# A change to a kernel

A Trainium2 kernel in raw Bass. Each change is traced through the code before it is run; then its result is given, and at the end why.

## The inputs

From the reference program:

~~~python
D_MODEL = 1024
BATCH = 1
SEQ = 512
DEPTH = 2
HEAD_DIM = 64
N_HEADS_A = 8
N_HEADS_B = 8
N_HEADS_C = 8
WIDTH_A = N_HEADS_A * HEAD_DIM
WIDTH_B = N_HEADS_B * HEAD_DIM
WIDTH_C = N_HEADS_C * HEAD_DIM
WIDTH_D = D_MODEL // 2
POOL_WINDOWS = (2, 4, 8, 16)
N_POOL_GROUPS = len(POOL_WINDOWS)
POOL_GROUP_DIM = WIDTH_D // N_POOL_GROUPS
CHUNK = 128
Q_BLOCK = 128
PLE_DIM = 256
N_EXPERT_GROUPS = 4
EXPERTS_PER_GROUP = 4
N_EXPERTS = N_EXPERT_GROUPS * EXPERTS_PER_GROUP
TOP_K_INNER = 2
D_EXPERT = 256
RMS_EPS = 1e-6
N_EVEN = (DEPTH + 1) // 2
N_ODD = DEPTH // 2
EVEN_IN = 2 * WIDTH_A + 3 * WIDTH_B
ODD_IN = 3 * WIDTH_C + N_HEADS_C + WIDTH_D
kernel_name = "hybrid_sgu_stickbreak_fox_pool_hmoe"
_drawn_inputs = setup_inputs
def setup_inputs(seed: int = 0) -> dict:
    key = jax.random.key(seed)
    ks = iter(jax.random.split(key, 32))
    nrm = lambda shape, scale: jax.random.normal(next(ks), shape, jnp.float32) * scale
    gain = lambda shape: 1.0 + 0.02 * jax.random.normal(next(ks), shape, jnp.float32)
    return {
        "x": nrm((BATCH, SEQ, D_MODEL), 1.0),
        "p": nrm((DEPTH, BATCH, SEQ, PLE_DIM), 1.0),
        "norm_mix": gain((DEPTH, D_MODEL)),
        "norm_ffn": gain((DEPTH, D_MODEL)),
        "even_w_in": nrm((N_EVEN, D_MODEL, EVEN_IN), D_MODEL ** -0.5),
        "sgu_w": nrm((N_EVEN, N_HEADS_A, CHUNK, CHUNK), CHUNK ** -0.5),
        "sgu_b": gain((N_EVEN, N_HEADS_A, CHUNK)),
        "sgu_norm": gain((N_EVEN, N_HEADS_A, HEAD_DIM)),
        "even_w_out": nrm((N_EVEN, WIDTH_A + WIDTH_B, D_MODEL), (WIDTH_A + WIDTH_B) ** -0.5),
        "odd_w_in": nrm((N_ODD, D_MODEL, ODD_IN), D_MODEL ** -0.5),
        "forget_bias": jax.random.uniform(next(ks), (N_ODD, N_HEADS_C), jnp.float32, 1.0, 4.0),
        "q_norm": gain((N_ODD, HEAD_DIM)),
        "k_norm": gain((N_ODD, HEAD_DIM)),
        "pool_w": nrm((N_ODD, N_POOL_GROUPS, POOL_GROUP_DIM, POOL_GROUP_DIM), POOL_GROUP_DIM ** -0.5),
        "pool_scale": 1.0 + 0.1 * jax.random.normal(next(ks), (N_ODD, WIDTH_D), jnp.float32),
        "odd_w_out": nrm((N_ODD, WIDTH_C + WIDTH_D, D_MODEL), (WIDTH_C + WIDTH_D) ** -0.5),
        "router_group_w": nrm((DEPTH, D_MODEL, N_EXPERT_GROUPS), D_MODEL ** -0.5),
        "router_group_b": nrm((DEPTH, N_EXPERT_GROUPS), 0.01),
        "router_expert_w": nrm((DEPTH, D_MODEL, N_EXPERTS), D_MODEL ** -0.5),
        "router_expert_b": nrm((DEPTH, N_EXPERTS), 0.01),
        "expert_w_gate": nrm((DEPTH, N_EXPERTS, D_MODEL, D_EXPERT), D_MODEL ** -0.5),
        "expert_w_up": nrm((DEPTH, N_EXPERTS, D_MODEL, D_EXPERT), D_MODEL ** -0.5),
        "expert_w_down": nrm((DEPTH, N_EXPERTS, D_EXPERT, D_MODEL), D_EXPERT ** -0.5),
        "ple_w_proj": nrm((DEPTH, PLE_DIM, D_MODEL), PLE_DIM ** -0.5),
        "ple_norm": gain((DEPTH, D_MODEL)),
        "ple_w_gate": nrm((DEPTH, D_MODEL, D_MODEL), D_MODEL ** -0.5),
    }
def setup_inputs(seed=0):
    import zlib
    import numpy as np
    out = dict(_drawn_inputs(seed))
    spreads = {}
    factors = {'sgu_b': 2.971,
     'sgu_norm': 4.409,
     'q_norm': 8.0,
     'k_norm': 8.0,
     'router_group_b': 22.626,
     'router_expert_b': 9.736,
     'ple_norm': 3.772,
     'norm_ffn': 3.391,
     'pool_scale': 3.436}
    for name, (base, spread) in spreads.items():
        noise = np.random.default_rng([zlib.crc32(name.encode()), seed]).standard_normal(out[name].shape)
        drawn = base * np.exp(spread * noise) if base else spread * noise
        out[name] = __import__('jax').numpy.asarray(drawn.astype(out[name].dtype))
    for name, factor in factors.items():
        out[name] = (out[name] * factor).astype(out[name].dtype)
    return out
~~~

## The kernel

This version passes the check below. Parts that the changes do not touch are left out, as marked.

~~~python
from contextlib import ExitStack
import numpy as np
import concourse.bass as bass
from concourse import mybir
F32 = mybir.dt.float32
F32R = mybir.dt.float32r
BF16 = mybir.dt.bfloat16
I32 = mybir.dt.int32
ALU = mybir.AluOpType
ACT = mybir.ActivationFunctionType
AX = mybir.AxisListType.X
P = 128
D = 1024
S = 512
MT = S // P
KD = D // P
HD = 64
NH = 8
W = NH * HD
DEPTH = 2
PLE = 256
KP = PLE // P
NE = 16
NG = 4
EG = NE // NG
DE = 256
OV = 7
OVT = OV + OV % 2
TILES = NE + OVT
EPS = 1e-6
SCALE = HD ** -0.5
NEG = -1e30
WINDOWS = (2, 4, 8, 16)
BW = P + 16
SMALL = 48
def constants():
    i = np.arange(P)
    ident = np.eye(P, dtype=np.float32)
    strict = np.where(i[None, :] >= i[:, None], NEG, 0.0)
    causal = np.where(i[None, :] > i[:, None], NEG, 0.0)
    before = (i[:, None] < i[None, :]).astype(np.float32)
# ... lines 42 to 62 left out
def trunk(nc, a, out):
    ctx = ExitStack()
    with ctx:
        def sb(name, shape, dt=F32):
            return ctx.enter_context(nc.sbuf_tensor(name, shape, dt))
        def sem(name):
            return ctx.enter_context(nc.semaphore(name))
        def sems(name, n=DEPTH):
            return [sem(f"{name}{i}") for i in range(n)]
        bank = [ctx.enter_context(nc.psum_tensor(f"bank{i}", [P, 512], F32)) for i in range(8)]
        h = sb("h", [P, MT, D])
        def at_(name, offset, shape, dt=F32):
            return nc.alloc_sbuf_tensor_at(name, shape, dt, offset=arena + offset)
        arena = nc.sbuf_base
        sb("arena", [P, 16 * 1024])
        KB = 1024
        xT = at_("xT", 0, [P, KD, S])
        xh = at_("xh", 0, [P, KD, S], F32R)
# ... lines 81 to 84 left out
        xl = at_("xl", 16 * KB, [P, KD, S], F32R)
        wh = at_("wh", 32 * KB, [P, 4, 2, 512], F32R)
        wl = at_("wl", 48 * KB, [P, 4, 2, 512], F32R)
# ... lines 88 to 135 left out
        ident, upto, ones, tril = (cf[:, i, :] for i in range(4))
        identb, strictb, causalb, beforeb, onesb = (cbf[:, i, :] for i in range(5))
        rows = lambda x: x.rearrange("p (m n) -> p m n", m=MT)
        VA, Q = rows(R1[:, 0:MT * W]), rows(R1[:, MT * W:])
        K, V = rows(R2[:, 0:MT * W]), rows(R2[:, MT * W:])
        U = y[:, :, 0:W]
        E = rows(R1[:, :])
# ... lines 143 to 156 left out
        def part(*shape):
            n = int(np.prod(shape))
            at[0] += n
            x = routing[:, at[0] - n:at[0]]
            names = " ".join(f"d{i}" for i in range(len(shape)))
            return x.rearrange(f"p ({names}) -> p {names}", **{f"d{i}": k for i, k in enumerate(shape)})
# ... lines 163 to 181 left out
        xg = nc.dram_tensor("xg", [TILES * P, D], F32, kind="Internal").ap()
        yg = nc.dram_tensor("yg", [TILES * P, D], F32, kind="Internal").ap()
        s_cbf, s_selin = sem("s_cbf"), sem("s_selin")
        s_grow, s_gT, s_gcol, s_sgin, s_wf = sem("s_grow"), sem("s_gT"), sem("s_gcol"), sem("s_sgin"), sem("s_wf")
        s_hi, s_lo, s_un = sem("s_hi"), sem("s_lo"), sem("s_un")
# ... lines 187 to 190 left out
        s_ss, s_rr = sem("s_ss"), sem("s_rr")
        s_t, s_tD, s_tA = sem("s_t"), sem("s_tD"), sem("s_tA")
        s_m, s_mD, s_mA = sem("s_m"), sem("s_mD"), sem("s_mA")
        s_z, s_pr, s_w, s_pt, s_ptv, s_o, s_ov = (sems(n) for n in ("s_z", "s_pr", "s_w", "s_pt", "s_ptv", "s_o", "s_ov"))
        s_qn, s_hs, s_hr = sems("s_qn"), sems("s_hs"), sems("s_hr")
# ... lines 196 to 199 left out
        s_third = sem("s_third")
        s_xh, s_ehi, s_elo, s_eun = (sems(n) for n in ("s_xh", "s_ehi", "s_elo", "s_eun"))
        s_lgx = sem("s_lgx")
        s_oh, s_wn = sems("s_oh"), sem("s_wn")
        s_pl, s_plv, s_pm, s_ph = sem("s_pl"), sem("s_plv"), sem("s_pm"), sem("s_ph")
        s_xn, s_lg = sems("s_xn"), sems("s_lg")
        s_lgv, s_ex, s_sel, s_rank, s_pos = (sem(n) for n in ("s_lgv", "s_ex", "s_sel", "s_rank", "s_pos"))
        s_sc, s_xl, s_gu, s_wd = sems("s_sc"), [sems(f"s_xl{l}_", 2) for l in range(2)], [sems(f"s_gu{l}_", 2) for l in range(2)], [sems(f"s_wd{l}_", 2) for l in range(2)]
        s_tx, s_xv, s_g, s_sil, s_act, s_at, s_atv = (sems(n) for n in ("s_tx", "s_xv", "s_g", "s_sil", "s_act", "s_at", "s_atv"))
        s_dn, s_yD, s_yA, s_st = sems("s_dn"), sems("s_yD"), sems("s_yA"), [sems(f"s_st{l}_", 2) for l in range(2)]
        s_ovi, s_end = sem("s_ovi"), sem("s_end")
        s_gam = [sems(f"s_ga{j}_", MT) for j in range(2)]
        s_cmb, s_e, s_pse, s_gt, s_h = sems("s_cmb"), sem("s_e"), sems("s_pse"), sems("s_gt"), sems("s_h")
        s_dve, s_act_, s_pool = sem("s_dve"), sem("s_actchain"), sem("s_poolchain")
        s_out = sem("s_out")
        def cols(w, c, k=KD):
            return w[:, c * 512:(c + 1) * 512].rearrange("(k p) n -> p k n", p=P)
        wi, wo = a["even_w_in"][0], a["even_w_out"][0]
        oi, oo = a["odd_w_in"][0], a["odd_w_out"][0]
        XD0 = 3 * W + NH
        chunks = [cols(wi, c) for c in (2, 3, 4, 1, 0)] + [cols(wo, 0), cols(wo, 1)]
        first = [0]
        ffn = []
        for l in range(DEPTH):
            ffn.append(len(chunks))
            chunks += [None, cols(a["ple_w_gate"][l], 0), cols(a["ple_w_gate"][l], 1)]
            if l == 0:
                first.append(len(chunks))
                chunks += [cols(oi, 0), cols(oi, 1), cols(oi, 2), oi[:, XD0:XD0 + W].rearrange("(k p) n -> p k n", p=P)]
                chunks += [cols(oo, 0), cols(oo, 1)]
        NIN = [5, 4]
        def chunk_ready(engine, c):
            engine.wait_ge(s_ring[c % 2], 16 * ((c + 1) // 2))
        TM, TF, TY, TP, TQ = range(5)
        GI, GO, GE, GG = range(4)
        SM, SF, SE, SP_ = range(4)
        before_t, before_tm, before_m, before_mD, before_mA = {}, {}, {}, {}, {}
        nt = ntm = nm = nD = nA = 0
        for l in range(DEPTH):
            for which, steps, both in ((TM, KD, 1), (TQ, 8, 0), (TY, [4, 0][l], 1), (TF, KD, 0), (TP, KD, 1)):
                before_t[l, which], before_tm[l, which] = nt, ntm
                nt += steps
                ntm += steps if both else steps // 2
            for which, groups, byD, byA in ((GI, MT * NIN[l], [6, 8][l], [14, 8][l]),
                                            (GO, 2 * MT, 2 * MT, 0), (GE, 2 * MT, 0, 2 * MT), (GG, 2 * MT, 0, 0)):
                before_m[l, which], before_mD[l, which], before_mA[l, which] = nm, nD, nA
                nm, nD, nA = nm + groups, nD + byD, nA + byA
        def turn_bank(l, which, j):
            return bank[5 if which == TY else (j + 4) % 8 if (l, which) == (0, TQ) else j][:, :]
        def steps_turned(l, which, n):
            return before_t[l, which] + n
        def steps_moved(l, which, n):
            return before_tm[l, which] + n
        def groups_done(l, which, n):
            return before_m[l, which] + n
        def movedD(l, which, n):
            return before_mD[l, which] + n
        def movedA(l, which, n):
            return before_mA[l, which] + n
        def by_vector(l, c, m):
            return m % 2 == 0 and not (l == 0 and c >= 3)
        def in_moved(l, c):
            n = sum(by_vector(l, k, m) for k in range(c) for m in range(MT))
            return movedD(l, GI, n), movedA(l, GI, MT * c - n)
        last_group = []
        for l in range(DEPTH):
            last_group += [groups_done(l, GI, MT * (j + 1)) for j in range(NIN[l])]
            last_group += [groups_done(l, which, n * MT) for which, n in ((GO, 1), (GO, 2), (GE, 2), (GG, 1), (GG, 2))]
        split = [c for c in range(len(chunks)) if chunks[c] is not None]
        def unit(c, j):
            return 4 * split.index(c) + j
        def weights(l, v, n):
            third = y[:, 0, W:] if l == 0 else attS[:, 0, 0:512]
            return attB[:, v % 3, 0:n] if v % 3 < 2 else third[:, 0:n]
        def place(e, p, i):
            if isinstance(e, int) and e < 4:
                return e, 1
            return p, i
        def place_down(e, p, i):
            if isinstance(e, int) and e < 3:
                return e, 1
            return 1 - p, i + p
        def gate_up_at(l, b):
            return gu[:, b, :, :] if b < 2 else ring[:, (ffn[l] + 1) % 2, :, :] if b == 2 else y[:, :, :].rearrange("p m (k n) -> p (m k) n", n=512)
        def gate_up_low_at(l, b):
            return glo[:, b, :, :] if b < 2 else ring_low[:, (ffn[l] + 1) % 2, :, :] if b == 2 else y_low[:, :, :]
        def down_at(l, b):
            return wd[:, b, :, :] if b < 2 else ring[:, ffn[l] % 2, 4:8, :].rearrange("p (f n) c -> p f (n c)", f=DE // P)
        def raw(c, j):
            return ring[:, c % 2, 2 * j:2 * j + 2, :]
        block = ctx.enter_context(nc.Block())
        @block.sync
        def _(sp):
            def chunk(c):
                if c >= 2 and c - 2 in split:
                    sp.wait_ge(s_lo, unit(c - 2, 3) + 1)
                elif c >= 2:
                    sp.wait_ge(s_m, last_group[c - 2])
                if chunks[c] is None:
                    l = ffn.index(c)
                    sp.dma_start(ring[:, c % 2, 0:2 * KP, :].rearrange("p (k n) c -> p k (n c)", k=KP),
                                 a["ple_w_proj"][l].rearrange("(k p) n -> p k n", p=P)).then_inc(s_ring[c % 2], 16)
                else:
                    sp.dma_start(ring[:, c % 2, :, :], chunks[c]).then_inc(s_ring[c % 2], 16)
            def load_gu(l, e, p):
                sp.dma_start(gu[:, p, :, 0:DE], a["expert_w_gate"][l, e].rearrange("(k p) f -> p k f", p=P)).then_inc(s_gu[l][p], 16)
                sp.dma_start(gu[:, p, :, DE:], a["expert_w_up"][l, e].rearrange("(k p) f -> p k f", p=P)).then_inc(s_gu[l][p], 16)
            def load_wd(l, e, p):
                sp.dma_start(wd[:, p, :, :], a["expert_w_down"][l, e].rearrange("(k p) n -> p k n", p=P)).then_inc(s_wd[l][p], 16)
            def zero(t0, t1):
                sp.dma_start(xg[t0 * P:t1 * P, :].rearrange("(t p) d -> p t d", p=P),
                             zeros.unsqueeze(1).to_broadcast([P, t1 - t0, D])).then_inc(s_xgz, 16)
# ... lines 312 to 320 left out
            for l in range(DEPTH):
# ... lines 322 to 331 left out
                if l == 0:
                    sp.wait_ge(s_t, steps_turned(0, TY, 4))
                sp.wait_ge(s_ov[l], NH // 2)
                sp.wait_ge(*((s_pm, 4) if l == 0 else (s_pl, 4)))
# ... lines 336 to 338 left out
                chunk(ffn[l])
                sp.wait_ge(s_lo, unit(ffn[l] - 1, 3) + 1)
                for half, name in enumerate(("expert_w_gate", "expert_w_up")):
                    sp.dma_start(gate_up_at(l, 2)[:, :, half * DE:(half + 1) * DE], a[name][l, 2].rearrange("(k p) f -> p k f", p=P))\
                        .then_inc(s_third, 16)
                sp.dma_start(down_at(l, 2), a["expert_w_down"][l, 2].rearrange("(k p) n -> p k n", p=P)).then_inc(s_third, 16)
                sp.wait_ge(s_m, last_group[ffn[l] - 1])
                for e in range(2):
                    load_gu(l, e, e)
# ... lines 348 to 351 left out
                def load_rows(t, p):
                    sp.wait_ge(s_tx[l], 2 * (t - 1))
                    sp.dma_start(xs[p], xg.rearrange("(t p) d -> t p d", p=P)[bass.ds(t, 1), :, :].rearrange("t p d -> p (t d)"))\
                        .then_inc(s_xl[l][p], 16)
                def load(t, p, expert):
                    load_rows(t, p)
                    sp.wait_ge(s_g[l], t - 1)
                    sp.dma_start(gu[:, p, :, 0:DE], a["expert_w_gate"][l, bass.ds(expert, 1)].rearrange("e (k p) f -> p (e k) f", p=P))\
                        .then_inc(s_gu[l][p], 16)
                    sp.dma_start(gu[:, p, :, DE:], a["expert_w_up"][l, bass.ds(expert, 1)].rearrange("e (k p) f -> p (e k) f", p=P))\
                        .then_inc(s_gu[l][p], 16)
# ... lines 363 to 382 left out
                chunk(ffn[l] + 1)
                sp.wait_ge(s_cmb[l], MT)
                chunk(ffn[l] + 2)
                if l == 0:
# ... lines 387 to 392 left out
        def _(sc):
            A = nc.scalar
            chain = [0]
            def link(ins):
                chain[0] += 1
                ins.then_inc(s_act_, 1)
                sc.wait_ge(s_act_, chain[0])
            sc.dma_start(cf[:, :, :], a["c_f"]).then_inc(s_ident, 16)
            for rows_, src in ((slice(0, 16), a["norm_mix"].rearrange("l (k p) -> (l k) p", p=P)),
                               (slice(16, 32), a["norm_ffn"].rearrange("l (k p) -> (l k) p", p=P)),
                               (slice(32, 40), a["sgu_b"][0]),
                               (slice(40, 44), a["pool_scale"][0].rearrange("(g p) -> g p", p=P))):
                sc.dma_start(grow[rows_, :], src).then_inc(s_grow, 16)
            for b, name in enumerate(("q_norm", "k_norm")):
                sc.dma_start(grow[44 + b:45 + b, :].rearrange("p (a d) -> p a d", a=2),
                             a[name].unsqueeze(1).to_broadcast([1, 2, HD])).then_inc(s_grow, 16)
            sc.dma_start(sgw, a["sgu_w"][0].rearrange("h t s -> t h s")).then_inc(s_sgin, 16)
            def load_constants():
                with nc.allow_non_contiguous_dma(reason="narrow weights"):
                    for dst, src in ((small[:, :], a["c_small"]),
# ... lines 413 to 422 left out
                                     (mixg[:, :], a["sgu_norm"][0].rearrange("h d -> (h d)").partition_broadcast(P))):
                        sc.dma_start(dst, src).then_inc(s_const, 16)
            def high(c, j):
                if c == 0:
                    sc.wait_ge(s_in[j], 32)
                elif j == 0:
                    chunk_ready(sc, c)
                q = split.index(c)
                if q and j < 3:
                    sc.wait_ge(s_un, 3 * (q - 1) + j + 1)
                elif q:
                    sc.wait_ge(s_m, last_group[split[q - 1]])
                A.copy(wh[:, j, :, :], raw(c, j)).then_inc(s_hi, 1)
            def highs(c):
                for j in range(4):
                    high(c, j)
            def turn_high(l, which, steps, put):
                for j in steps:
                    sc.wait_ge(s_t, steps_turned(l, which, j + 1))
                    put(j).then_inc(s_tA, 1)
            def stat(l, which, src, dst):
                done = MT * (4 * l + which) + dst
                if done:
                    sc.wait_ge(s_ss, done)
                A.activation(junk, src, ACT.Square, accum_out=ss[:, l, which, dst:dst + 1]).then_inc(s_ss, 1)
            def turn(l, which, n, put):
                for j in range(1, n, 2):
                    sc.wait_ge(s_t, steps_turned(l, which, j + 1))
                    put(j).then_inc(s_tA, 1)
            def output(g):
                c, m = g // MT, g % MT
                sc.dma_start(out[0, m * P:(m + 1) * P, c * 512:(c + 1) * 512], h[:, m, c * 512:(c + 1) * 512]).then_inc(s_out, 16)
            for l in range(DEPTH):
# ... lines 456 to 473 left out
                for c in range(NIN[l] + 1):
                    if l == 0 and c == 3:
                        sc.wait_ge(s_const, 16 * 12)
                        A.copy(wfh[:, :, :], wf[:, :, :]).then_inc(s_wf, 1)
                    if c and c < NIN[l]:
                        highs(first[l] + c)
# ... lines 480 to 487 left out
                    for m in range(MT):
                        if not by_vector(l, k, m):
                            sc.wait_ge(s_m, groups_done(l, GI, MT * k + m + 1))
                            x = dst[k][:, m, :]
                            b = bank[4 * (k % 2) + m][:, :]
# ... lines 493 to 507 left out
                for v in range(4 * NH + 5):
# ... lines 509 to 522 left out
                    if 3 <= v < 4 * NH + 3:
                        u = v - 3
                        n = (u % 4 + 1) * P
                        sc.wait_ge(s_pt[l], u + 1)
                        A.copy(attP[:, u % 2, 0:n], bank[2 + u % 2][:, 0:n]).then_inc(s_ptv[l], 1)
                    if l == 0 and v % 8 == 6 and v <= 30:
                        j = (v - 6) // 8
                        sc.wait_ge(s_t, steps_turned(0, TY, j + 1))
                        A.copy(xh[:, j, :], turn_bank(0, TY, j)).then_inc(s_tA, 1)
                    if l == 1 and v >= 7 and v % 8 == 7:
                        g = (v - 7) // 8
                        sc.wait_ge(s_pm, 4 + g + 1)
                        A.mul(xh[:, 4 + g, :], bank[5][:, :], pscale(g)).then_inc(s_ph, 1)
                    if v >= 12 and v % 8 == 4:
                        pair = (v - 12) // 8
                        sc.wait_ge(s_o[l], pair + 1)
                        A.copy(xh[:, [4, 0][l] + pair, :], bank[6 + pair % 2][:, :]).then_inc(s_oh[l], 1)
                highs(ffn[l] - 1)
                turn(l, TF, KD, lambda j: A.mul(xT[:, j, :], turn_bank(l, TF, j), gffn(l, j)))
# ... lines 542 to 545 left out
                for k in range(KP):
                    A.copy(pT[:, k, :], bank[6 + k][:, :]).then_inc(s_pse[l], 1)
                for g in range(2 * MT):
                    m, c = g // 2, g % 2
                    if g == 2:
                        sc.wait_ge(s_lgv, l + 1)
                        A.activation(exps[:, 1, :, :], exps[:, 0, :, :], ACT.Exp).then_inc(s_ex, 1)
                    sc.wait_ge(s_m, groups_done(l, GE, g + 1))
                    A.copy(E[:, m, c * 512:(c + 1) * 512], bank[2 + g % 4][:, :]).then_inc(s_mA, 1)
                    if c:
                        sc.wait_ge(s_mA, movedA(l, GE, g + 1))
                        stat(l, SE, E[:, m, :], m)
                def silu(e):
                    sc.wait_ge(s_g[l], e + 1)
                    A.activation(sil, bank[2][:, 0:DE], ACT.Silu).then_inc(s_sil[l], 1)
                def rows_high(e):
                    for b in range(2):
                        sc.wait_ge(s_tx[l], 2 * e + b + 1)
                        A.copy(xgh[:, 4 * b:4 * b + 4, :].rearrange("p k n -> p (k n)"), bank[b][:, :]).then_inc(s_xh[l], 1)
                def split_high(e, p, i):
                    b, loads = place(e, p, i)
# ... lines 567 to 572 left out
                    for j in range(4):
                        if not (isinstance(e, int) and e == 0):
                            if j < 3:
                                sc.wait_ge(s_eun[l], 3 * e + (j - 2))
                            else:
                                sc.wait_ge(s_g[l], e)
                        A.copy(ghi[:, 2 * j:2 * j + 2, :], gate_up_at(l, b)[:, 2 * j:2 * j + 2, :]).then_inc(s_ehi[l], 1)
                def act_moved(e):
                    sc.wait_ge(s_at[l], e + 1)
                    A.copy(actT, bank[3][:, 0:DE]).then_inc(s_atv[l], 1)
                def result(e, p):
                    sc.wait_ge(s_dn[l], 2 * e + 2)
                    A.copy(ys[p][:, 512:D], bank[5][:, :]).then_inc(s_yA[l], 1)
                def store(e, p, done):
                    sc.wait_ge(s_yD[l], e + 1)
                    sc.wait_ge(s_yA[l], e + 1)
                    sc.dma_start(yg.rearrange("(t p) d -> t p d", p=P)[bass.ds(e, 1), :, :].rearrange("t p d -> p (t d)"), ys[p])\
                        .then_inc(done, 16)
                def stage(e, p, i, stored, expert, b):
                    silu(e - 1)
                    rows_high(e)
                    split_high(e, p, i)
                    if stored:
                        sc.wait_ge(s_st[l][p], 16 * (i - 1))
                    result(e - 2, p)
                    if expert is not None:
                        sc.dma_start(wd[:, b, :, :], a["expert_w_down"][l, bass.ds(expert, 1)].rearrange("e (k p) n -> p (e k) n", p=P))\
                            .then_inc(s_wd[l][b], 16)
                    act_moved(e - 1)
                    store(e - 2, p, s_st[l][p])
                split_high(0, 0, 0)
                rows_high(0)
                silu(0)
                rows_high(1)
                split_high(1, 1, 0)
                act_moved(0)
                stage(2, 0, 1, False, 3, 0)
                stage(3, 1, 1, False, 4, 1)
                stage(4, 0, 2, True, None, None)
                stage(5, 1, 2, True, 5, 0)
                with sc.Fori(3, NE // 2) as i:
                    for p in range(2):
                        stage(2 * i + p, p, i, True, 2 * i + p, 1 - p)
                sc.wait_ge(s_ovi, l + 1)
                n = sc.value_load(ovi[0:1, OVT:OVT + 1], min_val=0, max_val=OVT // 2)
                with sc.If(n > 0):
                    with sc.Fori(0, n) as i:
                        for p in range(2):
                            expert = sc.value_load(ovi[0:1, bass.ds(2 * i + p, 1)], min_val=0, max_val=NE - 1)
                            stage(2 * i + (p + NE), p, i + NE // 2, True, expert, 1 - p)
                sc.sem_inc(s_last, 1)
                sc.wait_ge(s_st[l][0], 16 * n + 16 * (NE // 2 - 1))
                silu(2 * n + (NE - 1))
                result(2 * n + (NE - 2), 0)
                store(2 * n + (NE - 2), 0, s_st[l][0])
                act_moved(2 * n + (NE - 1))
                sc.wait_ge(s_st[l][1], 16 * n + 16 * (NE // 2 - 1))
                result(2 * n + (NE - 1), 1)
                store(2 * n + (NE - 1), 1, s_st[l][1])
                sc.wait_ge(s_st[l][0], 16 * n + 16 * NE // 2)
                sc.wait_ge(s_st[l][1], 16 * n + 16 * NE // 2)
                sc.sem_inc(s_end, 1)
                highs(ffn[l] + 1)
                for m in range(MT):
                    sc.wait_ge(s_cmb[l], m + 1)
                    if m == MT - 1:
                        turn_high(l, TP, range(KD), lambda j: A.copy(xh[:, j, :], turn_bank(l, TP, j)))
                    stat(l, SP_, h[:, m, :], m)
                highs(ffn[l] + 2)
                sc.wait_ge(s_rr, 4 * l + SP_ + 1)
                for g in range(2 * MT):
                    c, m = g // MT, g % MT
                    if l == 0 and g == MT:
                        for j in range(3):
                            high(first[1], j)
                    sc.wait_ge(s_m, groups_done(l, GG, g + 1))
                    if g >= 2:
                        sc.wait_ge(s_h[l], g - 1)
                    A.activation(gate[:, g % 2, :], bank[4 * c + m][:, :], ACT.Sigmoid, scale=rr[:, l, SP_, m:m + 1])\
                        .then_inc(s_gt[l], 1)
                    if l == 1 and g:
                        sc.wait_ge(s_h[1], g)
                        output(g - 1)
                if l == 0:
                    high(first[1], 3)
            sc.wait_ge(s_h[1], 2 * MT)
            output(2 * MT - 1)
            sc.wait_ge(s_out, 16 * 2 * MT)
        @block.gpsimd
        def _(pool):
            G = nc.gpsimd
            chain = [0]
            def link(ins):
                chain[0] += 1
                ins.then_inc(s_pool, 1)
                pool.wait_ge(s_pool, chain[0])
            pool.dma_start(cbf[:, :, :], a["c_bf"]).then_inc(s_cbf, 16)
            G.memset(zeros, 0.0).then_inc(s_zero, 1)
            link(G.memset(pw[:, :], -0.5))
            def root(dst, src, n, width, done):
                link(G.tensor_scalar(dst, src, 1.0 / n, EPS, ALU.mult, ALU.add))
                G.tensor_tensor(dst, dst, pw[:, 0:width], ALU.pow).then_inc(done, 1)
            def stat(l, which):
                pool.wait_ge(s_ss, MT * (4 * l + which + 1))
                root(rr[:, l, which, :], ss[:, l, which, :], D, MT, s_rr)
            for l in range(DEPTH):
# ... lines 679 to 704 left out
        def _(dve):
            Ve = nc.vector
            chain = [0]
            def link(ins):
                chain[0] += 1
                ins.then_inc(s_dve, 1)
                dve.wait_ge(s_dve, chain[0])
            def turn(l, which, n, put):
                for j in range(0, n, 2):
                    dve.wait_ge(s_t, steps_turned(l, which, j + 1))
                    put(j).then_inc(s_tD, 1)
            def over(x, n):
                return x.unsqueeze(2).to_broadcast([P, MT, n])
            def first_max(values, n, top, mask, t):
                link(Ve.tensor_reduce(top, values, AX, ALU.max))
                link(Ve.tensor_tensor(t[0], values, over(top, n), ALU.is_ge))
                link(Ve.tensor_tensor(t[1], t[0], small[:, NE - n:NE].unsqueeze(1).to_broadcast([P, MT, n]), ALU.mult))
                link(Ve.tensor_reduce(mxs[:, 7, :], t[1], AX, ALU.max))
                link(Ve.tensor_tensor(mask, t[1], over(mxs[:, 7, :], n), ALU.is_equal))
            def low(c, j):
                dve.wait_ge(s_hi, unit(c, j) + 1)
                Ve.tensor_tensor(wl[:, j, :, :], raw(c, j), f32(wh[:, j, :, :]), ALU.subtract).then_inc(s_lo, 1)
            def lows(c):
                for j in range(4):
                    low(c, j)
            def turn_low(l, which, steps, gain=None):
                for j in steps:
                    dve.wait_ge(s_tA, steps_moved(l, which, j + 1))
                    x, b = xl[:, j, :], turn_bank(l, which, j)
                    if gain:
                        ins = Ve.scalar_tensor_tensor(x, b, gain(j), f32(xh[:, j, :]), ALU.mult, ALU.subtract)
                    else:
                        ins = Ve.tensor_tensor(x, b, f32(xh[:, j, :]), ALU.subtract)
                    ins.then_inc(s_tD, 1)
            dve.wait_ge(s_gT, 1)
            Ve.tensor_copy(gcol[:, :], bank[7][:, 0:46]).then_inc(s_gcol, 1)
            dve.wait_ge(s_gcol, 1)
            for l in range(DEPTH):
# ... lines 743 to 755 left out
                for c in range(NIN[l] + 1):
                    if l == 0 and c == 4:
                        dve.wait_ge(s_wf, 1)
                        Ve.tensor_tensor(wfl[:, :, :], wf[:, :, :], f32(wfh[:, :, :]), ALU.subtract).then_inc(s_wf, 1)
                    if c == 1:
                        for j in range(3):
# ... lines 762 to 798 left out
                    if l == 1 and c == 2:
                        dve.wait_ge(s_fl, 1)
                        Ve.scalar_tensor_tensor(lf[:, 3, :, :], lf[:, 0, :, :], 0.0, lf[:, 2, :, :], ALU.min, ALU.subtract).then_inc(s_fc, 1)
                    if c == 0:
                        continue
                    k = c - 1
                    for m in range(MT):
                        if by_vector(l, k, m):
                            dve.wait_ge(s_m, groups_done(l, GI, MT * k + m + 1))
                            Ve.tensor_scalar(dst[k][:, m, :], bank[4 * (k % 2) + m][:, :], rr[:, l, SM, m:m + 1], None, ALU.mult)\
                                .then_inc(s_mD, 1)
# ... lines 810 to 841 left out
                def pair_out(pair):
                    dve.wait_ge(s_oh[l], pair + 1)
                    k = [4, 0][l] + pair
                    Ve.tensor_tensor(xl[:, k, :], bank[6 + pair % 2][:, :], f32(xh[:, k, :]), ALU.subtract).then_inc(s_ov[l], 1)
                for v in range(4 * NH + 6):
                    if v < 4 * NH:
# ... lines 848 to 875 left out
                    if l == 0 and v % 8 == 7 and v <= 31:
                        j = (v - 7) // 8
                        dve.wait_ge(s_tA, steps_moved(0, TY, j + 1))
                        Ve.tensor_tensor(xl[:, j, :], turn_bank(0, TY, j), f32(xh[:, j, :]), ALU.subtract).then_inc(s_tD, 1)
                    if l == 1 and v >= 5 and v % 8 == 5 and v <= 29:
                        dve.wait_ge(s_pl, (v - 5) // 8 + 1)
                        Ve.tensor_copy(pT2, bank[4][:, :]).then_inc(s_plv, 1)
                    if l == 1 and v >= 8 and v % 8 == 0:
                        g = (v - 8) // 8
                        dve.wait_ge(s_ph, g + 1)
                        Ve.scalar_tensor_tensor(xl[:, 4 + g, :], bank[5][:, :], pscale(g), f32(xh[:, 4 + g, :]),
                                                ALU.mult, ALU.subtract).then_inc(s_y[1], 1)
                lows(ffn[l] - 1)
                for g in range(2 * MT):
                    c, m = g // MT, g % MT
                    dve.wait_ge(s_m, groups_done(l, GO, g + 1))
                    hh = h[:, m, c * 512:(c + 1) * 512]
                    Ve.tensor_tensor(hh, hh, bank[4 * c + m][:, :], ALU.add).then_inc(s_mD, 1)
# ... lines 894 to 909 left out
                first_max(le[:, :, :], NE, mxs[:, 2, :], mask2[:, :, :], (t16[:, 0, :, :], t16[:, 1, :, :]))
                Ve.tensor_tensor(exps[:, 0, :, 4:5], mxs[:, 2, :].unsqueeze(2), mxs[:, 1, :].unsqueeze(2), ALU.subtract).then_inc(s_lgv, 1)
                Ve.tensor_tensor(selb[:, :, :], mask1[:, :, :], mask2[:, :, :], ALU.add).then_inc(s_sel, 1)
                dve.wait_ge(s_mD, movedD(l, GO, 2 * MT))
                dve.wait_ge(s_pg[l], 32)
                def normalised(m):
                    Ve.scalar_tensor_tensor(y[:, m, :], h[:, m, :], rr[:, l, SF, m:m + 1], frow, ALU.mult, ALU.mult).then_inc(s_xn[l], 1)
# ... lines 917 to 954 left out
                def rows_low(e):
                    for b in range(2):
                        dve.wait_ge(s_xh[l], 2 * e + b + 1)
                        part = lambda x: x[:, 4 * b:4 * b + 4, :].rearrange("p k n -> p (k n)")
                        Ve.tensor_tensor(part(xgl), bank[b][:, :], f32(part(xgh)), ALU.subtract).then_inc(s_xv[l], 1)
                def split_low(e, b):
                    for j in range(4):
                        dve.wait_ge(s_ehi[l], 4 * e + j + 1)
                        unit_ = slice(2 * j, 2 * j + 2)
                        Ve.tensor_tensor(gate_up_low_at(l, b)[:, unit_, :], gate_up_at(l, b)[:, unit_, :], f32(ghi[:, unit_, :]), ALU.subtract).then_inc(s_elo[l], 1)
                def activations(e):
                    dve.wait_ge(s_sil[l], e + 1)
                    Ve.tensor_tensor(act, sil, bank[2][:, DE:2 * DE], ALU.mult).then_inc(s_act[l], 1)
                def result(e, p):
                    dve.wait_ge(s_dn[l], 2 * e + 1)
                    Ve.tensor_copy(ys[p][:, 0:512], bank[4][:, :]).then_inc(s_yD[l], 1)
                def stage(e, p, i, stored):
                    activations(e - 1)
                    rows_low(e)
                    split_low(e, place(e, p, i)[0])
                    if stored:
                        dve.wait_ge(s_st[l][p], 16 * (i - 1))
                    result(e - 2, p)
                split_low(0, 0)
                rows_low(0)
                activations(0)
                rows_low(1)
                split_low(1, 1)
                stage(2, 0, 1, False)
                dve.wait_ge(s_rr, 4 * l + SE + 1)
                dve.wait_ge(s_pg[l], 32)
                for m in range(MT):
                    if m == 2:
                        stage(3, 1, 1, False)
                    ins = Ve.scalar_tensor_tensor(E[:, m, :], E[:, m, :], rr[:, l, SE, m:m + 1], pgain, ALU.mult, ALU.mult)
                link(ins)
                stage(4, 0, 2, True)
                stage(5, 1, 2, True)
                with dve.Fori(3, NE // 2) as i:
                    for p in range(2):
                        stage(2 * i + p, p, i, True)
                n = dve.value_load(ovi[0:1, OVT:OVT + 1], min_val=0, max_val=OVT // 2)
                with dve.If(n > 0):
                    with dve.Fori(0, n) as i:
                        for p in range(2):
                            stage(2 * i + (p + NE), p, i + NE // 2, True)
                dve.wait_ge(s_st[l][0], 16 * n + 16 * (NE // 2 - 1))
                activations(2 * n + (NE - 1))
                result(2 * n + (NE - 2), 0)
                dve.wait_ge(s_st[l][1], 16 * n + 16 * (NE // 2 - 1))
                result(2 * n + (NE - 1), 1)
                lows(ffn[l] + 1)
                for m in range(MT):
                    dve.wait_ge(s_gam[0][m], 16 * (l + 1))
                    link(Ve.scalar_tensor_tensor(h[:, m, :], y[:, m, :], wts[:, 0, m:m + 1], h[:, m, :], ALU.mult, ALU.add))
                    dve.wait_ge(s_gam[1][m], 16 * (l + 1))
                    Ve.scalar_tensor_tensor(h[:, m, :], G2[:, m, :], wts[:, 1, m:m + 1], h[:, m, :], ALU.mult, ALU.add).then_inc(s_cmb[l], 1)
                turn_low(l, TP, range(KD))
                lows(ffn[l] + 2)
                for g in range(2 * MT):
                    c, m = g // MT, g % MT
                    if l == 0 and g == MT:
                        for j in range(3):
                            low(first[1], j)
                    dve.wait_ge(s_gt[l], g + 1)
                    part = slice(c * 512, (c + 1) * 512)
                    link(Ve.tensor_tensor(E[:, m, part], E[:, m, part], gate[:, g % 2, :], ALU.mult))
                    Ve.tensor_tensor(h[:, m, part], h[:, m, part], E[:, m, part], ALU.add).then_inc(s_h[l], 1)
                if l == 0:
                    low(first[1], 3)
        @block.tensor
        def _(pe):
            T = nc.tensor
            both = (TM, TY, TP)
            def turn_step(l, which, j, m, src):
                mm = T.transpose(turn_bank(l, which, j)[:, m * P:(m + 1) * P], src(j, m), ident)
                if m == MT - 1:
                    mm.then_inc(s_t, 1)
            def turn(l, which, steps, src, ready=None):
                for j in steps:
                    for m in range(MT):
                        if ready:
                            ready(j, m)
                        turn_step(l, which, j, m, src)
            def turn_by_tile(l, which, steps, src, ready):
                for m in range(MT):
                    ready(m)
                    for j in steps:
                        turn_step(l, which, j, m, src)
            def turned(l, which, n):
                pe.wait_ge(s_tD, steps_moved(l, which, n if which in both else (n + 1) // 2))
                pe.wait_ge(s_tA, steps_moved(l, which, n if which in both else n // 2))
            def three(dst, x0, x1, w0, w1, start, stop):
                T.matmul(dst, x0, w0, start=start, stop=False)
                T.matmul(dst, x0, w1, start=False, stop=False)
                return T.matmul(dst, x1, w0, start=False, stop=stop)
            def product(c, banks, before=None):
                for j in range(4):
                    pe.wait_ge(s_lo, unit(c, j) + 1)
                    for k in (2 * j, 2 * j + 1):
                        if before and k:
                            before(k)
                        for m in range(MT):
                            if before and k == 0:
                                before(0, m)
                            tok = slice(m * P, (m + 1) * P)
                            mm = three(banks[m][:, :], xh[:, k, tok], xl[:, k, tok], wh[:, j, k % 2, :], wl[:, j, k % 2, :],
                                       k == 0, k == KD - 1)
                            if k == KD - 1:
                                mm.then_inc(s_m, 1)
                    if j < 3:
                        mm.then_inc(s_un, 1)
            def group(dst, m, w, nk, x=None):
                for k in range(nk):
                    mm = T.matmul(dst, (x if x is not None else xT)[:, k, m * P:(m + 1) * P], w(k), start=(k == 0), stop=(k == nk - 1))
                return mm
            pe.wait_ge(s_ident, 16)
            for l in range(DEPTH):
                hrow = lambda j, m: h[:, m, j * P:(j + 1) * P]
                if l == 0:
                    turn_by_tile(0, TM, range(KD - 1), hrow, lambda m: pe.wait_ge(s_in[m], 16))
                    pe.wait_ge(s_grow, 16 * 6)
                    T.transpose(bank[7][:, 0:46], grow[:, :], ident[0:46, 0:46]).then_inc(s_gT, 1)
                    pe.wait_ge(s_gcol, 1)
                    turn(0, TM, [KD - 1], hrow)
                else:
                    turn_by_tile(1, TM, range(KD // 2), hrow, lambda m: pe.wait_ge(s_h[0], m + 1))
                    turn_by_tile(1, TM, range(KD // 2, KD), hrow, lambda m: pe.wait_ge(s_h[0], MT + m + 1))
                def with_first_chunk(k, m=0):
                    if k == 0:
# ... lines 1085 to 1106 left out
                def cumulate(k, m=0):
                    if k == 6:
                        pe.wait_ge(s_fc, 1)
                        pe.wait_ge(s_mD, in_moved(1, 2)[0])
                        pe.wait_ge(s_mA, in_moved(1, 2)[1])
                        for i in range(MT):
                            for j in range(i + 1):
                                mm = T.matmul(bank[7][0:NH, i * P:(i + 1) * P], lf[:, 3, j, :], upto if i == j else ones,
                                              start=(j == 0), stop=(j == i))
                        mm.then_inc(s_fa, 1)
# ... lines 1117 to 1130 left out
                def heads_input(j, m):
                    if m == 0 and j % 4 == 0:
                        pe.wait_ge(s_mD, in_moved(l, NIN[l] - 1 + j // 4)[0])
                        pe.wait_ge(s_mA, in_moved(l, NIN[l] - 1 + j // 4)[1])
# ... lines 1135 to 1137 left out
                def mix(g):
                    if g == 0:
                        pe.wait_ge(s_qn[0], 1)
                    else:
                        pe.wait_ge(s_y[0], 2 * g)
                    for b in range(2):
                        hd = 2 * g + b
                        mm = T.matmul(bank[4][:, 256 * b:256 * b + 256], sguT[:, hd, :], VA[:, :, hd * HD:(hd + 1) * HD], start=True, stop=True)
                    mm.then_inc(s_pm, 1)
                def mixed_turned(j):
                    pe.wait_ge(s_y[0], 2 * j + 2)
                    if j:
                        turned(0, TY, j)
                    turn(0, TY, [j], lambda j, m: y[:, m, j * P:(j + 1) * P])
                def pool_means(g):
                    if g:
                        pe.wait_ge(s_plv, g)
                    for j in range(MT):
                        width = BW if j < MT - 1 else P
                        mm = T.matmul(bank[4][:, j * P:j * P + width], y[:, j, W + g * P:W + (g + 1) * P],
                                      bands[:, 1 if j == 0 else 0, g, 0:width], start=(j == 0), stop=(j == MT - 1),
                                      skip_group_check=True)
                    mm.then_inc(s_pl, 1)
                def pool_mix(g):
                    pe.wait_ge(s_plv, g + 1)
                    if g:
                        pe.wait_ge(s_y[1], g)
                    T.matmul(bank[5][:, :], poolw[:, g, :], pT2, start=True, stop=True).then_inc(s_pm, 1)
# ... lines 1166 to 1208 left out
                def with_out_projection(k, m=0):
                    if m:
                        return
                    if l == 0 and k < 4:
                        turned(0, TY, k + 1)
                    if l == 1 and k < 4 or l == 0 and k >= 4:
                        pe.wait_ge(s_ov[l], k % 4 + 1)
                    if l == 1 and k >= 4:
                        pe.wait_ge(s_y[1], k - 4 + 1)
                for c in range(2):
                    product(ffn[l] - 2 + c, bank[4 * c:4 * c + 4], None if c else with_out_projection)
                turn(l, TF, range(KD), lambda j, m: h[:, m, j * P:(j + 1) * P],
                     lambda j, m: pe.wait_ge(s_mD, movedD(l, GO, MT * (j // 4) + m + 1)) if j % 4 == 0 else None)
                pe.wait_ge(s_const, 16 * 12)
                for k in range(KD):
# ... lines 1224 to 1239 left out
                def embed(g):
                    if g >= 4:
                        pe.wait_ge(s_mA, movedA(l, GE, g - 3))
                    group(bank[2 + g % 4][:, :], g // 2, lambda k: wp[:, k, (g % 2) * 512:(g % 2 + 1) * 512], KP, pT).then_inc(s_m, 1)
                embed(0)
                pe.wait_ge(s_sel, l + 1)
# ... lines 1246 to 1256 left out
                def rows_turned(e, p, i):
                    pe.wait_ge(s_xl[l][p], 16 * i + 16)
                    turn_rows(e, p)
                def turn_rows(e, p):
                    for b in range(2):
                        for k in range(4):
                            mm = T.transpose(bank[b][:, k * P:(k + 1) * P], xs[p][:, (4 * b + k) * P:(4 * b + k + 1) * P], ident)
                        mm.then_inc(s_tx[l], 1)
                def gate_up(e, b):
                    pe.wait_ge(s_xv[l], 2 * e + 2)
                    for j in range(4):
                        pe.wait_ge(s_elo[l], 4 * e + j + 1)
                        for k in (2 * j, 2 * j + 1):
                            mm = three(bank[2][:, :], xgh[:, k, :], xgl[:, k, :], ghi[:, k, :], gate_up_low_at(l, b)[:, k, :], k == 0, k == KD - 1)
                        mm.then_inc((s_eun if j < 3 else s_g)[l], 1)
                def act_turned(e):
                    pe.wait_ge(s_act[l], e + 1)
                    for f in range(DE // P):
                        mm = T.transpose(bank[3][:, f * P:(f + 1) * P], act[:, f * P:(f + 1) * P], ident)
                    mm.then_inc(s_at[l], 1)
                def down(e, p, i):
                    b, loads = place_down(e, p, i)
                    if b == 2:
                        pe.wait_ge(s_third, 48 * (l + 1))
                    else:
                        pe.wait_ge(s_wd[l][b], 16 * loads)
                    pe.wait_ge(s_atv[l], e + 1)
                    if not (isinstance(e, int) and e == 0):
                        pe.wait_ge(s_yD[l], e)
                        pe.wait_ge(s_yA[l], e)
                    for c in range(2):
                        for f in range(DE // P):
                            mm = T.matmul(bank[4 + c][:, :], actT[:, f * P:(f + 1) * P], down_at(l, b)[:, f, c * 512:(c + 1) * 512],
                                          start=(f == 0), stop=(f == DE // P - 1))
                        mm.then_inc(s_dn[l], 1)
                rows_turned(0, 0, 0)
                gate_up(0, 0)
                rows_turned(1, 1, 0)
                act_turned(0)
                gate_up(1, 1)
                def stage(e, p, i):
                    rows_turned(e, p, i)
                    down(e - 2, p, i - 1)
                    act_turned(e - 1)
                    gate_up(e, place(e, p, i)[0])
                stage(2, 0, 1)
                stage(3, 1, 1)
                stage(4, 0, 2)
                stage(5, 1, 2)
                with pe.Fori(3, NE // 2) as i:
                    for p in range(2):
                        stage(2 * i + p, p, i)
                pe.wait_ge(s_ovi, l + 1)
                n = pe.value_load(ovi[0:1, OVT:OVT + 1], min_val=0, max_val=OVT // 2)
                with pe.If(n > 0):
                    with pe.Fori(0, n) as i:
                        for p in range(2):
                            stage(2 * i + (p + NE), p, i + NE // 2)
                down(2 * n + (NE - 2), 0, n + (NE // 2 - 1))
                act_turned(2 * n + (NE - 1))
                down(2 * n + (NE - 1), 1, n + (NE // 2 - 1))
                turn_by_tile(l, TP, range(KD), hrow, lambda m: pe.wait_ge(s_cmb[l], m + 1))
                for c in range(2):
                    product(ffn[l] + 1 + c, bank[4 * c:4 * c + 4],
                            None if c else lambda k, m=0: turned(l, TP, max(k, m) + 1) if k == 0 or k >= 4 else None)
                pe.wait_ge(s_gt[l], 2 * MT)
_OUT = ((1, 512, 1024), "float32")
def kernel(**inputs):
    import numpy as _np
    import concourse.bacc as _bacc
    from concourse import mybir as _mybir
    from concourse.bass_utils import run_bass_kernel_spmd as _run
    nc = _bacc.Bacc("TRN2", target_bir_lowering=False, num_devices=1)
    arrays, aps = {}, {}
    for name, value in {**inputs, **constants()}.items():
        v = _np.ascontiguousarray(value)
        arrays[f"in_{name}_dram"] = v
        aps[name] = nc.dram_tensor(f"in_{name}_dram", v.shape, _mybir.dt.from_np(v.dtype), kind="ExternalInput").ap()
    out = nc.dram_tensor("out_dram", _OUT[0], _mybir.dt.from_np(_np.dtype(_OUT[1])), kind="ExternalOutput").ap()
    trunk(nc, aps, out)
    r = _run(nc, [arrays], core_ids=[0])
    return r.results[0]["out_dram"]
~~~

## The check

Each version is built for the chip and then run in the instruction-level simulator with its race detector on. The run must end, and the outputs must be finite and agree with the reference within bounds. A version can fail by a data race, a semaphore race, a deadlock, NaN or inf, wrong values, a read of memory that it has not written, or a refusal by the build. The simulator fills memory that was never written with NaN and refuses most reads of bytes that still belong to an earlier tile.

## Change 1, to the kernel above

~~~diff
--- before.py
+++ after.py
@@ -236,7 +236,7 @@
         before_t, before_tm, before_m, before_mD, before_mA = {}, {}, {}, {}, {}
         nt = ntm = nm = nD = nA = 0
         for l in range(DEPTH):
-            for which, steps, both in ((TM, KD, 1), (TQ, 8, 0), (TY, [4, 0][l], 1), (TF, KD, 0), (TP, KD, 1)):
+            for which, steps, both in ((TM, KD, 1), (TQ, 8, 0), (TY, [4, 0][l], 1), (TF, KD, 0), (TP, 2 * KD, 1)):
                 before_t[l, which], before_tm[l, which] = nt, ntm
                 nt += steps
                 ntm += steps if both else steps // 2
@@ -244,6 +244,8 @@
                                             (GO, 2 * MT, 2 * MT, 0), (GE, 2 * MT, 0, 2 * MT), (GG, 2 * MT, 0, 0)):
                 before_m[l, which], before_mD[l, which], before_mA[l, which] = nm, nD, nA
                 nm, nD, nA = nm + groups, nD + byD, nA + byA
+        def ple_turn(q):
+            return bank[4 + q % KD // 2][:, q % 2 * 256:q % 2 * 256 + 256], slice(q // KD * 256, q // KD * 256 + 256)
         def turn_bank(l, which, j):
             return bank[5 if which == TY else (j + 4) % 8 if (l, which) == (0, TQ) else j][:, :]
         def steps_turned(l, which, n):
@@ -635,8 +637,9 @@
                 highs(ffn[l] + 1)
                 for m in range(MT):
                     sc.wait_ge(s_cmb[l], m + 1)
-                    if m == MT - 1:
-                        turn_high(l, TP, range(KD), lambda j: A.copy(xh[:, j, :], turn_bank(l, TP, j)))
+                    if m % 2:
+                        turn_high(l, TP, range(m // 2 * KD, m // 2 * KD + KD),
+                                  lambda q: A.copy(xh[:, q % KD, ple_turn(q)[1]], ple_turn(q)[0]))
                     stat(l, SP_, h[:, m, :], m)
                 highs(ffn[l] + 2)
                 sc.wait_ge(s_rr, 4 * l + SP_ + 1)
@@ -1009,7 +1012,11 @@
                     link(Ve.scalar_tensor_tensor(h[:, m, :], y[:, m, :], wts[:, 0, m:m + 1], h[:, m, :], ALU.mult, ALU.add))
                     dve.wait_ge(s_gam[1][m], 16 * (l + 1))
                     Ve.scalar_tensor_tensor(h[:, m, :], G2[:, m, :], wts[:, 1, m:m + 1], h[:, m, :], ALU.mult, ALU.add).then_inc(s_cmb[l], 1)
-                turn_low(l, TP, range(KD))
+                    if m % 2:
+                        for q in range(m // 2 * KD, m // 2 * KD + KD):
+                            dve.wait_ge(s_tA, steps_moved(l, TP, q + 1))
+                            src, tok = ple_turn(q)
+                            Ve.tensor_tensor(xl[:, q % KD, tok], src, f32(xh[:, q % KD, tok]), ALU.subtract).then_inc(s_tD, 1)
                 lows(ffn[l] + 2)
                 for g in range(2 * MT):
                     c, m = g // MT, g % MT
@@ -1315,10 +1322,30 @@
                 down(2 * n + (NE - 2), 0, n + (NE // 2 - 1))
                 act_turned(2 * n + (NE - 1))
                 down(2 * n + (NE - 1), 1, n + (NE // 2 - 1))
-                turn_by_tile(l, TP, range(KD), hrow, lambda m: pe.wait_ge(s_cmb[l], m + 1))
-                for c in range(2):
-                    product(ffn[l] + 1 + c, bank[4 * c:4 * c + 4],
-                            None if c else lambda k, m=0: turned(l, TP, max(k, m) + 1) if k == 0 or k >= 4 else None)
+                c = ffn[l] + 1
+                for half in range(2):
+                    for m in (2 * half, 2 * half + 1):
+                        pe.wait_ge(s_cmb[l], m + 1)
+                        for j in range(KD):
+                            if half and m % 2 == 0:
+                                turned(l, TP, j + 1)
+                            place_ = ple_turn(half * KD + j)[0][:, m % 2 * P:(m % 2 + 1) * P]
+                            mm = T.transpose(place_, hrow(j, m), ident)
+                            if m % 2:
+                                mm.then_inc(s_t, 1)
+                    for j in range(4):
+                        pe.wait_ge(s_lo, unit(c, j) + 1)
+                        for k in (2 * j, 2 * j + 1):
+                            turned(l, TP, half * KD + k + 1)
+                            for m in (2 * half, 2 * half + 1):
+                                tok = slice(m * P, (m + 1) * P)
+                                mm = three(bank[m][:, :], xh[:, k, tok], xl[:, k, tok], wh[:, j, k % 2, :], wl[:, j, k % 2, :],
+                                           k == 0, k == KD - 1)
+                                if k == KD - 1:
+                                    mm.then_inc(s_m, 1)
+                        if half and j < 3:
+                            mm.then_inc(s_un, 1)
+                product(c + 1, bank[4:8])
                 pe.wait_ge(s_gt[l], 2 * MT)
 _OUT = ((1, 512, 1024), "float32")
 def kernel(**inputs):
~~~

### Trace

1. Hunks in order.
 - Count table: TP now has `2 * KD` = 16 steps per layer, for s_t, s_tD and s_tA.
 - New `ple_turn(q)`: a 256-column half of one of banks 4 to 7, plus a 256-token slice.
 - ScalarE: `turn_high` runs at m = 1 and m = 3, copying half-banks into xh.
 - VectorE: the `turn_low` after the combine loop becomes subtractions at m = 1 and m = 3, writing xl.
 - TensorE: transposes and the first gate product are split into two token halves. Banks 0 to 3 accumulate, banks 4 to 7 stage, and s_t, s_m, s_un are incremented by hand. The second product loses nothing but its position.

2. Indexing. `4 + q % KD // 2` parses as 4 + ((q % 8) // 2). q = 0 gives bank 4 columns 0:256, tokens 0:256. q = 1 gives bank 4 columns 256:512. q = 7 gives bank 7 columns 256:512. q = 8 gives bank 4 columns 0:256, tokens 256:512. q = 15 gives bank 7, upper columns. Each bank therefore holds two steps, where `turn_bank(l, TP, j)` gave each step its own bank. All slices are in bounds.

3. Do the s_t counts match? TensorE increments s_t only for odd m, 8 times for m = 1 and 8 for m = 3, so 16. ScalarE waits for `steps_turned(l, TP, q + 1)`, q from 0 to 15, and increments s_tA 16 times. VectorE waits on s_tA and increments s_tD 16 times. The table adds 16 to both before_t and before_tm, since `both` is 1. Layer 1's bases shift by the same amount everywhere. The counts agree.

4. Are s_m and s_un still right? Half 0 increments s_m for m = 0 and 1 at k = 7, half 1 for m = 2 and 3: four in token order, as `groups_done(l, GG, g + 1)` needs. s_un is incremented under `if half and j < 3`, so three times, and only after half 1's use of unit j. `high` of chunk c + 1 waits for those before overwriting wh[:, j], and j = 3 waits for `last_group`. wl is protected because `low` waits on s_hi. Nothing overwrites a weight unit between the two halves.

5. Can the three engines stall? After `highs(ffn[l] + 1)`, ScalarE needs s_cmb 1, then 2, then s_t. VectorE issues combines 0 and 1 before its first q wait. TensorE transposes m = 0 at s_cmb 1 and m = 1 at s_cmb 2, which releases q = 0 to 7. Half 0's product needs s_lo for the chunk, and `lows(ffn[l] + 1)` precedes the combine loop. VectorE then does combines 2 and 3, which release half 1. ScalarE reaches `highs(ffn[l] + 2)` only after q = 15, and its s_un waits are met by half 1. No cycle.

6. Does half 1 overwrite staging that is still being read? Its m = 2 transposes carry `turned(l, TP, j + 1)`, which at j = 0 covers only q = 0 while q = 1 shares bank 4. But half 0's product has already waited `turned(l, TP, half * KD + k + 1)` with k = 7, hence 8 steps on both s_tD and s_tA. All half 0 readers are finished. The inner wait is redundant and this place is sound.

7. What happens inside one half at the completing tile? Take m = 1.
 - j = 0: transpose into bank 4 columns 128:256, then `mm.then_inc(s_t, 1)`.
 - j = 1: `if half and m % 2 == 0` is false, so no wait. The transpose goes into bank 4 columns 384:512 on all 128 partitions.
 - ScalarE, released at s_t step 1, runs `A.copy(xh[:, 0, 0:256], bank 4 columns 0:256)`.
 Is anything ordering that copy against the j = 1 transpose? ScalarE waits for step 1 only, and TensorE waits for nothing. So a TensorE write and a ScalarE read of bank 4, in the same quadrants, are unordered. The bytes differ, but the Trainium skill's PSUM page says a pair of engines on one bank and quadrant at once raises PSUM_COLLISION even at disjoint columns, and that guarding must go by bank, not address.

8. The readers raise the same question. After copying q = 0, ScalarE increments s_tA and continues to q = 1, needing only s_t step 2. VectorE, released by s_tA step 1, runs `Ve.tensor_tensor(xl[:, 0, tok], src, ...)` reading bank 4 columns 0:256. ScalarE's q = 1 copy reads bank 4 columns 256:512. No wait orders these. Reads against reads collide as well, by the same page. Middle trip: q = 4 and 5 in bank 6 behave identically. Last trip: q = 14 and 15 in bank 7, in half 1, likewise, and TensorE's m = 3 transpose at j = 15 - 8 = 7 follows the release of q = 14 without a wait. Every even q has this exposure in both layers.

9. Did the removed form have it? `turn_by_tile` with `turn_bank` put step j in bank j, and ScalarE read it only after tile m = 3 had filled it. VectorE's subtraction of bank j ran beside ScalarE's copy of bank j + 1, and TensorE's next transpose went to bank j + 1. Those were disjoint banks. The exposure is new, created by packing two steps per bank.

10. Product banks 0 to 3 in half 0: the last expert readers of banks 0 and 1 were covered by s_xv in `gate_up`, bank 2 by s_act, and bank 3 by s_atv in `down`. Banks 4 and 5 feed `result`. VectorE's read precedes its s_cmb increment. ScalarE's bank 5 read precedes its s_end increment; the line that makes the gathers wait for s_end is left out. The old code wrote bank 5 behind the same s_cmb wait. The first product's accumulation groups sit one per bank in banks 0 to 3 and the transposes go to banks 4 to 7, so the transposes' flag clearing hurts no sum.

11. xh and xl are now written from s_cmb 2 on, where formerly s_cmb 4 was required. They sit in the arena at 0 and 16 KB. Whether G2 or another buffer read by combines 2 and 3 overlaps them lies in left-out declarations, so that stays open. An overlap would again be a memory race. h itself is safe: VectorE's final h updates follow s_gt.

12. Operands: fp32 PSUM sources, one per VectorE instruction, with an SBUF second input and F32R outputs in SBUF. They are the same kinds as before, only 256 wide. `product(c + 1, bank[4:8])` follows `turned` up to step 16, so staging is drained before it is overwritten.

13. Weighing: counts, deadlock, weights and cross-half reuse hold. The fault is the shared staging bank: the step 2i + 1 transpose against ScalarE's read of step 2i, then VectorE against ScalarE in one bank. It is met first in layer 0 at m = 1, bank 4. The values would probably be right if the accesses did not disturb each other, so the remaining doubt is whether the checker works by bank. The forecast is a PSUM bank conflict.

Verdict before the run: it fails with a data race (chance of passing: 14 in 100).

### Result

The version failed with a data race.

~~~text
PsumBankConflict: PSUM bank conflict (core 0): Activation READ(bank4) and the earlier PE WRITE(bank4) both use PSUM bank 4, partitions 0-31, and nothing orders them: the earlier instruction is PE instruction #1769 and engine Activation is only synchronized with PE instructions through #1768.
Prior Instruction I-6276 :  PE Matmult out=[dt.float32@bank4_set+384:[[512, 128], [1, 128]]] in=[dt.float32@cf_set:[[512, 128], [1, 128]], dt.float32@h_set+1152:[[4096, 128], [1, 128]]] start_tensor_calc=True stop_tensor_calc=True is_transpose=True tile_size=(128, 128) tile_position=(0, 0)  update:S[s_t]++1
Current Instruction I-1372 : ACT TensorCopy wait:S[s_t]>=29 out=[dt.float32r@xh_50_set:[[4096, 128], [1, 256]]] in=[dt.float32@bank4_set:[[512, 128], [1, 256]]]  update:S[s_tA]++1
~~~

## Trying a fix

Step 7 found it: PE's bank4+384 write (I-6276, #1769) is the j = 1 transpose; ACT's copy (I-1372) waits s_t>=29, 28 + step 1, thus only #1768. Step 8's readers share it. One step per complete bank, covering two k, orders both pairs.

~~~diff
--- before.py
+++ after.py
@@ -237,5 +237,5 @@
         nt = ntm = nm = nD = nA = 0
         for l in range(DEPTH):
-            for which, steps, both in ((TM, KD, 1), (TQ, 8, 0), (TY, [4, 0][l], 1), (TF, KD, 0), (TP, 2 * KD, 1)):
+            for which, steps, both in ((TM, KD, 1), (TQ, 8, 0), (TY, [4, 0][l], 1), (TF, KD, 0), (TP, KD, 1)):
                 before_t[l, which], before_tm[l, which] = nt, ntm
                 nt += steps
@@ -246,5 +246,6 @@
                 nm, nD, nA = nm + groups, nD + byD, nA + byA
         def ple_turn(q):
-            return bank[4 + q % KD // 2][:, q % 2 * 256:q % 2 * 256 + 256], slice(q // KD * 256, q // KD * 256 + 256)
+            r, t = q % 4, q // 4 * 256
+            return bank[4 + r][:, :].rearrange("p (k n) -> p k n", k=2), slice(2 * r, 2 * r + 2), slice(t, t + 256)
         def turn_bank(l, which, j):
             return bank[5 if which == TY else (j + 4) % 8 if (l, which) == (0, TQ) else j][:, :]
@@ -639,6 +640,6 @@
                     sc.wait_ge(s_cmb[l], m + 1)
                     if m % 2:
-                        turn_high(l, TP, range(m // 2 * KD, m // 2 * KD + KD),
-                                  lambda q: A.copy(xh[:, q % KD, ple_turn(q)[1]], ple_turn(q)[0]))
+                        turn_high(l, TP, range(m // 2 * 4, m // 2 * 4 + 4),
+                                  lambda q: A.copy(xh[:, ple_turn(q)[1], ple_turn(q)[2]], ple_turn(q)[0]))
                     stat(l, SP_, h[:, m, :], m)
                 highs(ffn[l] + 2)
@@ -1014,8 +1015,8 @@
                     Ve.scalar_tensor_tensor(h[:, m, :], G2[:, m, :], wts[:, 1, m:m + 1], h[:, m, :], ALU.mult, ALU.add).then_inc(s_cmb[l], 1)
                     if m % 2:
-                        for q in range(m // 2 * KD, m // 2 * KD + KD):
+                        for q in range(m // 2 * 4, m // 2 * 4 + 4):
                             dve.wait_ge(s_tA, steps_moved(l, TP, q + 1))
-                            src, tok = ple_turn(q)
-                            Ve.tensor_tensor(xl[:, q % KD, tok], src, f32(xh[:, q % KD, tok]), ALU.subtract).then_inc(s_tD, 1)
+                            src, ks, tok = ple_turn(q)
+                            Ve.tensor_tensor(xl[:, ks, tok], src, f32(xh[:, ks, tok]), ALU.subtract).then_inc(s_tD, 1)
                 lows(ffn[l] + 2)
                 for g in range(2 * MT):
@@ -1329,13 +1330,13 @@
                         for j in range(KD):
                             if half and m % 2 == 0:
-                                turned(l, TP, j + 1)
-                            place_ = ple_turn(half * KD + j)[0][:, m % 2 * P:(m % 2 + 1) * P]
+                                turned(l, TP, j // 2 + 1)
+                            place_ = ple_turn(j // 2)[0][:, j % 2, m % 2 * P:(m % 2 + 1) * P]
                             mm = T.transpose(place_, hrow(j, m), ident)
-                            if m % 2:
+                            if m % 2 and j % 2:
                                 mm.then_inc(s_t, 1)
                     for j in range(4):
                         pe.wait_ge(s_lo, unit(c, j) + 1)
                         for k in (2 * j, 2 * j + 1):
-                            turned(l, TP, half * KD + k + 1)
+                            turned(l, TP, half * 4 + j + 1)
                             for m in (2 * half, 2 * half + 1):
                                 tok = slice(m * P, (m + 1) * P)
~~~

Each bank is released after its fourth transpose, ScalarE copies it whole, and VectorE follows through s_tA while ScalarE moves to another bank. Four steps per half give 8 in the table for s_t, s_tA and s_tD. The product waits for step j + 1 of its half, and half 1's reuse waits stay within half 0. What remains open is whether xh or xl, now written before combines 2 and 3, overlap their left-out inputs; that is the main risk. Chance of passing: 82 in 100.

The patched version passed the check.

The run confirms that releasing each full bank removes the reported conflict and that nothing hidden behind it failed, the early writing of xh and xl included; the patched version was not run on a chip. It cures the fault and keeps the two token halves. It gives up the separate release of the two k blocks in a bank. The `turned` wait before half 1's m = 2 transposes still adds nothing, because half 0's product has already waited for the same steps, and no other printed place needs the same mend.

## Why change 1 failed

The deciding rule is in the Trainium skill's PSUM page: accesses of two different engines to one bank and quadrant must be ordered, even at disjoint columns and even when both read. Before the change, `turn_bank` gave each TP step its own bank, released after tile m = 3, and `s_tA` ordered VectorE's read behind ScalarE's. The page records PSUM_COLLISION and wrong reads on trn2, so a chip would be harmed whenever the two accesses overlap in time (not run).

The trace in hindsight. The forecast of the trace was right, and step 7 decided it. Step 10 has one false phrase, "Product banks 0 to 3 in half 0": half 0 takes m = 0 and 1, so it writes banks 0 and 1, and banks 2 and 3 come in half 1. The finding is untouched.

The pair of readers in step 8, VectorE reading q = 0 beside ScalarE reading q = 1, is not in the message; the patched version merges the two into one step, so both engines go through a bank in turn. Step 13's doubt whether the checker works by bank is settled. Steps 10 and 11 left gather ordering and arena overlap open on left-out lines; the patched version keeps the early writing and passed.

To carry over. When a change packs several handshake steps into one PSUM bank, check every access to that bank and quadrant by one engine against every access by another. Some wait must order each such pair, in either direction, even where the columns are disjoint and even where both engines only read. Releasing a reader only after the last write of the round to that bank is one way; making the later write wait for the reader is another.
